# Splitting the GLA output gating of heads 0 to 2 between VectorE (RMS scaling) and GpSimd (gate multiply)

A Trainium2 kernel in raw Bass, reviewed for correctness before it was run.

## The reference

~~~python
import math
import jax, jax.numpy as jnp
from jax import lax
import numpy as np
D_MODEL = 1024
BATCH = 1
SEQ = 1024
DEPTH = 2
DEC_BATCH = 8
DEC_SEQ = 1
PAST_LEN = 2048
PAGE_SIZE = 128
N_A = DEPTH // 2
N_B = DEPTH - N_A
GLA_HEADS = 4
GLA_DK = D_MODEL // 2 // GLA_HEADS
GLA_DV = (3 * D_MODEL // 4) // GLA_HEADS
GLA_QK = GLA_HEADS * GLA_DK
GLA_V = GLA_HEADS * GLA_DV
GLA_RANK = 16
GLA_TAU = 16.0
GLA_CHUNK = 64
HEAD_DIM = 64
DIL_KV_HEADS = 4
DIL_PAIRS = ((128, 1), (512, 4), (2048, 16))
N_GROUPS = len(DIL_PAIRS)
WIN_MAX = max(w for w, _ in DIL_PAIRS)
B_Q = N_GROUPS * DIL_KV_HEADS * HEAD_DIM
B_KV = DIL_KV_HEADS * HEAD_DIM
MEM_TOKENS = 256
MEM_HEADS = 4
MEM_Q = MEM_HEADS * HEAD_DIM
A_SPLITS = [GLA_QK, 2 * GLA_QK, 2 * GLA_QK + GLA_V, 2 * GLA_QK + 2 * GLA_V,
            2 * GLA_QK + 2 * GLA_V + GLA_RANK]
A_IN = 2 * GLA_QK + 2 * GLA_V + GLA_RANK + MEM_Q
A_OUT = GLA_V + MEM_Q
B_IN = B_Q + MEM_Q
B_OUT = B_KV + MEM_Q
D_FF = -(-8 * D_MODEL // (3 * 256)) * 256
ROPE_THETA = 10000.0
EPS = 1e-6
ATTN_SCALE = HEAD_DIM ** -0.5
kernel_name = "yoco_gla_dilated_window_decoder_step"
def rms_norm(x, g):
    xf = x.astype(jnp.float32)
    y = xf * lax.rsqrt(jnp.mean(xf * xf, axis=-1, keepdims=True) + EPS)
    return (y * g.astype(jnp.float32)).astype(x.dtype)
def rope(x, pos):
    half = x.shape[-1] // 2
    inv = ROPE_THETA ** (-jnp.arange(half, dtype=jnp.float32) / half)
    ang = pos.astype(jnp.float32)[:, None] * inv[None, :]
    cos = jnp.cos(ang)[None, :, None, :]
    sin = jnp.sin(ang)[None, :, None, :]
    xf = x.astype(jnp.float32)
    x1, x2 = xf[..., :half], xf[..., half:]
    return jnp.concatenate([x1 * cos - x2 * sin, x2 * cos + x1 * sin], axis=-1).astype(x.dtype)
def swiglu(x, w_gu, w_down):
    g, u = jnp.split(x @ w_gu, 2, axis=-1)
    return (jax.nn.silu(g) * u) @ w_down
def gla_chunked(q, k, v, log_a, h0):
    Bn, T, H, DK = q.shape
    DV = v.shape[-1]
    C = GLA_CHUNK if T >= GLA_CHUNK else T
    pad = (-T) % C
    q, k, v, log_a = [t.astype(jnp.float32) for t in (q, k, v, log_a)]
    if pad:
        pw = ((0, 0), (0, pad), (0, 0), (0, 0))
        q, k, v, log_a = [jnp.pad(t, pw) for t in (q, k, v, log_a)]
    nc = (T + pad) // C
    def to_chunks(t):
        return jnp.moveaxis(t.reshape(Bn, nc, C, *t.shape[2:]), 1, 0)
    causal = jnp.asarray(np.tril(np.ones((C, C), dtype=bool)))[None, :, :, None, None]
    def step(h, inp):
        qc, kc, vc, ac = inp
        b = jnp.cumsum(ac, axis=1)
        diff = b[:, :, None] - b[:, None, :]
        decay = jnp.exp(jnp.where(causal, diff, -jnp.inf))
        scores = jnp.einsum('bihd,bjhd,bijhd->bhij', qc, kc, decay)
        o = (jnp.einsum('bhij,bjhe->bihe', scores, vc)
             + jnp.einsum('bihd,bhde->bihe', qc * jnp.exp(b), h))
        b_last = b[:, -1]
        k_dec = kc * jnp.exp(b_last[:, None] - b)
        h_new = jnp.exp(b_last)[..., None] * h + jnp.einsum('bjhd,bjhe->bhde', k_dec, vc)
        return h_new, o
    h_T, o = lax.scan(step, h0.astype(jnp.float32), tuple(to_chunks(t) for t in (q, k, v, log_a)))
    o = jnp.moveaxis(o, 0, 1).reshape(Bn, nc * C, H, DV)[:, :T]
    return o, h_T.astype(h0.dtype)
def dilated_band_attn(q, k, v, dil, n_keys):
    Bn, S, H, Dh = q.shape
    n = n_keys
    L = S // dil
    nb = -(-L // n)
    Lp = nb * n
    def resid(t):
        t = jnp.swapaxes(t.reshape(Bn, L, dil, H, Dh), 1, 2)
        t = jnp.pad(t, ((0, 0), (0, 0), (0, Lp - L), (0, 0), (0, 0)))
        return t.reshape(Bn, dil, nb, n, H, Dh)
    qb, kb, vb = resid(q), resid(k), resid(v)
    def with_prev(t):
        prev = jnp.pad(t, ((0, 0), (0, 0), (1, 0), (0, 0), (0, 0), (0, 0)))[:, :, :-1]
        return jnp.concatenate([prev, t], axis=3)
    kk, vv = with_prev(kb), with_prev(vb)
    i = np.arange(n)[:, None]
    j = np.arange(2 * n)[None, :]
    dist = i + n - j
    local = (dist >= 0) & (dist <= n)
    blk = np.arange(nb)[:, None, None]
    valid = jnp.asarray(local[None] & ~((blk == 0) & (j[None] < n)))
    s = jnp.einsum('brnqhd,brnkhd->brnhqk', qb, kk, preferred_element_type=jnp.float32) * ATTN_SCALE
    s = jnp.where(valid[None, None, :, None], s, -jnp.inf)
    m = jnp.max(s, axis=-1, keepdims=True)
    p = jnp.exp(s - m)
    l = jnp.sum(p, axis=-1)
    o = jnp.einsum('brnhqk,brnkhd->brnqhd', p, vv.astype(jnp.float32))
    o = o / jnp.swapaxes(l, 3, 4)[..., None]
    lse = jnp.swapaxes(m[..., 0] + jnp.log(l), 3, 4)
    def back(t):
        t = t.reshape(Bn, dil, Lp, *t.shape[4:])[:, :, :L]
        t = jnp.swapaxes(t, 1, 2)
        return t.reshape(Bn, S, *t.shape[3:])
    return back(o), back(lse)
def dilated_gather_attn(q, kbuf, vbuf, dil, n_keys):
    T = q.shape[1]
    Lb = kbuf.shape[1] - T
    idx = Lb + np.arange(T)[:, None] - dil * np.arange(n_keys + 1)[None, :]
    valid = jnp.asarray(idx >= 0)
    idx = np.maximum(idx, 0)
    kg = kbuf[:, idx]
    vg = vbuf[:, idx]
    s = jnp.einsum('bthd,btjhd->bthj', q, kg, preferred_element_type=jnp.float32) * ATTN_SCALE
    s = jnp.where(valid[None, :, None, :], s, -jnp.inf)
    m = jnp.max(s, axis=-1, keepdims=True)
    p = jnp.exp(s - m)
    l = jnp.sum(p, axis=-1)
    o = jnp.einsum('bthj,btjhd->bthd', p, vg.astype(jnp.float32)) / l[..., None]
    return o, m[..., 0] + jnp.log(l)
def mem_kv(mem, g_norm, w_mem_kv, g_mk):
    Bn, M, _ = mem.shape
    mk, mv = jnp.split(rms_norm(mem, g_norm) @ w_mem_kv, 2, axis=-1)
    mk = rms_norm(mk.reshape(Bn, M, MEM_HEADS, HEAD_DIM), g_mk)
    return mk, mv.reshape(Bn, M, MEM_HEADS, HEAD_DIM)
def mem_attend(mq, g_mq, mk, mv):
    Bn, T, _ = mq.shape
    q = rms_norm(mq.reshape(Bn, T, MEM_HEADS, HEAD_DIM), g_mq)
    s = jnp.einsum('bthd,bmhd->bhtm', q, mk, preferred_element_type=jnp.float32) * ATTN_SCALE
    p = jax.nn.softmax(s, axis=-1)
    o = jnp.einsum('bhtm,bmhd->bthd', p, mv.astype(jnp.float32))
    return o.reshape(Bn, T, MEM_Q)
def shared_kv(h, kv_norm, w_kv, g_k, pos):
    Bn, T, _ = h.shape
    k, v = jnp.split(rms_norm(h, kv_norm) @ w_kv, 2, axis=-1)
    k = rope(rms_norm(k.reshape(Bn, T, DIL_KV_HEADS, HEAD_DIM), g_k), pos)
    return k, v.reshape(Bn, T, DIL_KV_HEADS, HEAD_DIM)
def trunk(x, pos, gla_h0, mem_k, mem_v, win_k, win_v,
          norm1, norm2, a_w_in, a_w_gate2, a_b_gate, a_g_onorm, a_w_out,
          kv_norm, w_kv, g_k, b_w_in, b_g_q, b_w_out, g_mem_q, w_ffn_gu, w_ffn_down):
    Bn, T, _ = x.shape
    h = x
    gla_states = []
    k_sh = v_sh = kbuf = vbuf = None
    for li in range(DEPTH):
        hn = rms_norm(h, norm1[li])
        if li < N_A:
            q, k, v, g, glr, mq = jnp.split(hn @ a_w_in[li], A_SPLITS, axis=-1)
            log_a = jax.nn.log_sigmoid((glr @ a_w_gate2[li] + a_b_gate[li]).astype(jnp.float32)) / GLA_TAU
            o, h_T = gla_chunked(
                (q * GLA_DK ** -0.5).reshape(Bn, T, GLA_HEADS, GLA_DK),
                k.reshape(Bn, T, GLA_HEADS, GLA_DK),
                v.reshape(Bn, T, GLA_HEADS, GLA_DV),
                log_a.reshape(Bn, T, GLA_HEADS, GLA_DK),
                gla_h0[li])
            gla_states.append(h_T)
            o = rms_norm(o, a_g_onorm[li]).astype(h.dtype) * jax.nn.silu(g.reshape(Bn, T, GLA_HEADS, GLA_DV))
            tok = o.reshape(Bn, T, GLA_V)
            w_out = a_w_out[li]
        else:
            bi = li - N_A
            qd, mq = jnp.split(hn @ b_w_in[bi], [B_Q], axis=-1)
            qd = rope(rms_norm(qd.reshape(Bn, T, N_GROUPS * DIL_KV_HEADS, HEAD_DIM), b_g_q[bi]), pos)
            qd = qd.reshape(Bn, T, N_GROUPS, DIL_KV_HEADS, HEAD_DIM)
            outs, lses = [], []
            for gi, (win, dil) in enumerate(DIL_PAIRS):
                if win_k is None:
                    o_g, l_g = dilated_band_attn(qd[:, :, gi], k_sh, v_sh, dil, win // dil)
                else:
                    o_g, l_g = dilated_gather_attn(qd[:, :, gi], kbuf, vbuf, dil, win // dil)
                outs.append(o_g)
                lses.append(l_g)
            wts = jax.nn.softmax(jnp.stack(lses, 0), axis=0)
            o = jnp.einsum('gbth,gbthd->bthd', wts, jnp.stack(outs, 0))
            tok = o.reshape(Bn, T, B_KV).astype(h.dtype)
            w_out = b_w_out[bi]
        mem_o = mem_attend(mq, g_mem_q[li], mem_k[li], mem_v[li]).astype(h.dtype)
        h = h + jnp.concatenate([tok, mem_o], axis=-1) @ w_out
        h = h + swiglu(rms_norm(h, norm2[li]), w_ffn_gu[li], w_ffn_down[li])
        if li == N_A - 1:
            k_sh, v_sh = shared_kv(h, kv_norm, w_kv, g_k, pos)
            if win_k is not None:
                kbuf = jnp.concatenate([win_k, k_sh.astype(win_k.dtype)], axis=1)
                vbuf = jnp.concatenate([win_v, v_sh.astype(win_v.dtype)], axis=1)
    return h, jnp.stack(gla_states, 0), k_sh, v_sh
def setup_inputs(seed: int = 0) -> dict:
    key = jax.random.key(seed)
    ks = iter(jax.random.split(key, 32))
    def nrm(shape, scale):
        return jax.random.normal(next(ks), shape, jnp.float32) * scale
    def gain(shape):
        return 1.0 + nrm(shape, 0.05)
    win_rows = min(WIN_MAX, PAST_LEN)
    return {
        "x_prompt": nrm((BATCH, SEQ, D_MODEL), 1.0),
        "x_sample": nrm((DEC_BATCH, DEC_SEQ, D_MODEL), 1.0),
        "state_gla": nrm((N_A, DEC_BATCH, GLA_HEADS, GLA_DK, GLA_DV), 0.5),
        "cache_win_k": nrm((DEC_BATCH, win_rows, DIL_KV_HEADS, HEAD_DIM), 1.0),
        "cache_win_v": nrm((DEC_BATCH, win_rows, DIL_KV_HEADS, HEAD_DIM), 1.0),
        "cache_mem_k": nrm((DEPTH, DEC_BATCH, MEM_TOKENS, MEM_HEADS, HEAD_DIM), 1.0),
        "cache_mem_v": nrm((DEPTH, DEC_BATCH, MEM_TOKENS, MEM_HEADS, HEAD_DIM), 1.0),
        "mem_prompt": nrm((BATCH, MEM_TOKENS, D_MODEL), 1.0),
        "norm1": gain((DEPTH, D_MODEL)),
        "norm2": gain((DEPTH, D_MODEL)),
        "a_w_in": nrm((N_A, D_MODEL, A_IN), D_MODEL ** -0.5),
        "a_w_gate2": nrm((N_A, GLA_RANK, GLA_QK), GLA_RANK ** -0.5),
        "a_b_gate": nrm((N_A, GLA_QK), 0.1),
        "a_g_onorm": gain((N_A, GLA_DV)),
        "a_w_out": nrm((N_A, A_OUT, D_MODEL), A_OUT ** -0.5),
        "kv_norm": gain((D_MODEL,)),
        "w_kv": nrm((D_MODEL, 2 * B_KV), D_MODEL ** -0.5),
        "g_k": gain((HEAD_DIM,)),
        "b_w_in": nrm((N_B, D_MODEL, B_IN), D_MODEL ** -0.5),
        "b_g_q": gain((N_B, HEAD_DIM)),
        "b_w_out": nrm((N_B, B_OUT, D_MODEL), B_OUT ** -0.5),
        "mem_norm": gain((DEPTH, D_MODEL)),
        "w_mem_kv": nrm((DEPTH, D_MODEL, 2 * MEM_Q), D_MODEL ** -0.5),
        "g_mem_q": gain((DEPTH, HEAD_DIM)),
        "g_mem_k": gain((DEPTH, HEAD_DIM)),
        "w_ffn_gu": nrm((DEPTH, D_MODEL, 2 * D_FF), D_MODEL ** -0.5),
        "w_ffn_down": nrm((DEPTH, D_FF, D_MODEL), D_FF ** -0.5),
    }
def reference(x_prompt, x_sample, state_gla, cache_win_k, cache_win_v, cache_mem_k, cache_mem_v,
              mem_prompt, norm1, norm2, a_w_in, a_w_gate2, a_b_gate, a_g_onorm, a_w_out,
              kv_norm, w_kv, g_k, b_w_in, b_g_q, b_w_out, mem_norm, w_mem_kv, g_mem_q, g_mem_k,
              w_ffn_gu, w_ffn_down):
    weights = (norm1, norm2, a_w_in, a_w_gate2, a_b_gate, a_g_onorm, a_w_out,
               kv_norm, w_kv, g_k, b_w_in, b_g_q, b_w_out, g_mem_q, w_ffn_gu, w_ffn_down)
    mks, mvs = [], []
    for li in range(DEPTH):
        mk, mv = mem_kv(mem_prompt, mem_norm[li], w_mem_kv[li], g_mem_k[li])
        mks.append(mk)
        mvs.append(mv)
    mem_k_p = jnp.stack(mks, 0)
    mem_v_p = jnp.stack(mvs, 0)
    h0_p = jnp.zeros((N_A, x_prompt.shape[0], GLA_HEADS, GLA_DK, GLA_DV), x_prompt.dtype)
    pos_p = jnp.arange(x_prompt.shape[1], dtype=jnp.int32)
    y_prompt, gla_p, k_p, v_p = trunk(x_prompt, pos_p, h0_p, mem_k_p, mem_v_p, None, None, *weights)
    keep = min(WIN_MAX, x_prompt.shape[1])
    win_k_p = k_p[:, -keep:]
    win_v_p = v_p[:, -keep:]
    pos_s = PAST_LEN + jnp.arange(x_sample.shape[1], dtype=jnp.int32)
    y_sample, gla_s, k_s, v_s = trunk(x_sample, pos_s, state_gla, cache_mem_k, cache_mem_v,
                                      cache_win_k, cache_win_v, *weights)
    return (y_prompt, y_sample, gla_p, gla_s, win_k_p, win_v_p, k_s, v_s, mem_k_p, mem_v_p)
_drawn_inputs = setup_inputs
def setup_inputs(seed=0):
    import zlib
    import numpy as np
    out = dict(_drawn_inputs(seed))
    spreads = {}
    factors = {'b_g_q': 8.0, 'g_mem_q': 8.0}
    for name, (base, spread) in spreads.items():
        noise = np.random.default_rng([zlib.crc32(name.encode()), seed]).standard_normal(out[name].shape)
        drawn = base * np.exp(spread * noise) if base else spread * noise
        out[name] = __import__('jax').numpy.asarray(drawn.astype(out[name].dtype))
    for name, factor in factors.items():
        out[name] = (out[name] * factor).astype(out[name].dtype)
    return out
~~~

## The kernel before

This version passed the check below.

Parts that the change does not touch are left out, as marked.

~~~python
from contextlib import ExitStack
import numpy as np
import concourse.bass as bass
from concourse import mybir
F32 = mybir.dt.float32
F32R = mybir.dt.float32r
BF16 = mybir.dt.bfloat16
U8 = mybir.dt.uint8
ACT = mybir.ActivationFunctionType
ALU = mybir.AluOpType
AX = mybir.AxisListType
P = 128
D = 1024
KT = D // P
SEQ, NB = 1024, 8
T = SEQ + NB
CH = T // 3
NCH = 3
MEM = 256
HD = 64
H = 4
DV = 192
NBLK = SEQ // P
FF = 2816
JFF = FF // (2 * P)
EPS = 1e-6
WSLOT = 3
NSTAGE = 5
NWIN = 129
GROUPS = ((P, 1), (512, 4), (2048, 16))
A_M, A_R, A_Q, A_K, A_V, A_G = range(0, 2), (2,), range(3, 7), range(7, 11), range(11, 17), range(17, 23)
NA_IN = 23
B_M, B_K, B_Q, B_V = range(0, 2), range(2, 4), range(4, 10), range(10, 12)
NB_IN = 12
NB_NORM = 30
U_MEM = 0
U_AIN = U_MEM + 8
U_AOUT = U_AIN + NA_IN
U_FFA = U_AOUT + KT
U_KV = U_FFA + 6 * JFF
U_BOUT = U_KV + NB_IN
U_FFB = U_BOUT + 4
NUNIT = U_FFB + 6 * JFF
G_N1, G_N2, G_KV, G_MN = 0, 16, 32, 40
G_MQ, G_MK, G_Q, G_K, G_ON, G_BIAS = 56, 58, 60, 61, 62, 64
NG = 68
def chunk(c):
    return slice(c * CH, (c + 1) * CH)
NCST = 776
# ... lines 50 to 82 left out
W_STEPS = [(2, range(0, 4), 0, False), (2, range(4, 8), 0, False),
           (0, range(0, 4), 0, False), (0, range(1, 4), 1, True), (1, range(0, 4), 0, False),
           (0, range(4, 8), 0, False), (0, range(4, 8), 1, True), (1, range(4, 8), 0, False), (1, range(4, 8), 4, True)]
W_HALF = (5, 9)
MAX_ORDER = [(0, 0), (1, 0), (0, 1), (0, 2), (1, 1), (1, 2)]
NW = len(W_STEPS)
def trunk_program(nc, x_d, mem_d, w_d, cst_d, lvl_d, tri_d, gain_d, gate2_d, rope_d, state_d,
# ... lines 90 to 92 left out
    with ctx:
        def at(name, shape, offset, dt=F32):
            return nc.alloc_sbuf_tensor_at(name, shape, dt, offset=offset)
        def bank(i):
            return ctx.enter_context(nc.psum_tensor(f"bank{i}", [P, 512], F32))
        def sem(name):
            return ctx.enter_context(nc.semaphore(name))
        ROW = T * 4
        O_W = 16512
# ... lines 102 to 104 left out
        O_X = O_W + 36864
        x_hi = at("x_hi", [P, KT, T], O_X, F32R)
        x_lo = at("x_lo", [P, KT, T], O_X + KT * ROW, F32R)
        O_H = O_X + 2 * KT * ROW
        h = at("h", [P, KT, T], O_H)
        O_C = O_H + KT * ROW
# ... lines 111 to 121 left out
        O_L = O_C + 18144
# ... lines 123 to 132 left out
        O_V = O_L + 8 * ROW
# ... lines 134 to 187 left out
        O_S = O_X + 63744
# ... lines 189 to 192 left out
        O_WS = O_W + 12288
# ... lines 194 to 208 left out
        g_spill = nc.dram_tensor("g_spill", [P, 6, T], F32, kind="Internal").ap()
        h_spill = nc.dram_tensor("h_spill", [P, KT, T], F32, kind="Internal").ap()
# ... lines 211 to 257 left out
        HN_MK, HN_MQA = 0, 4
        HEAD_A = ([(mk_raw[:, i // 2, i % 2], G_MK + i // 2, mk_t[:, i // 2, i % 2]) for i in range(4)]
                  + [(mq_a[:, i % 2, chunk(i // 2)], G_MQ, mq_a[:, i % 2, chunk(i // 2)]) for i in range(2 * NCH)])
        STEPS_A, STEPS_B, STEPS_AO = steps_of(NA_IN), steps_of(NB_IN), steps_of(KT)
        MEM_TURN = range(6, 10)
        STEPS_BO = [(t, c) for t in range(KT) for c in range(NCH)]
# ... lines 264 to 271 left out
        STAGED = [(t, c) for t, c in STEPS_B if t in B_Q[2:]]
# ... lines 273 to 276 left out
        HEAD_B = [(place_b(t, c), dest_b(t)[1], c) for t, c in STEPS_B[:NB_NORM]]
        ROPE_B = [i for i, (t, c) in enumerate(STEPS_B[:NB_NORM]) if t not in B_M]
        ROPE_STAGED = [ROPE_B.index(STEPS_B.index(tc)) for tc in STAGED]
        ROPE_K = 6
        HN_B = 10
        MEM_AT = ([12 + 3 * i for i in range(NBLK)], [6 + 3 * i for i in range(NBLK)])
        GATE_STEP = MEM_AT[0][-1] + 7
        MM_AIN = 0
        MM_AOUT = MM_AIN + 2 * NA_IN
        MM_FFA = MM_AOUT + 2 * KT
        MM_FF = 4 * 2 + 23
        MM_KV = MM_FFA + MM_FF * JFF
        MM_BOUT = MM_KV + 2 * NB_IN
        MM_FFB = MM_BOUT + 20
        EV_KV = 8 + 3 * NA_IN
        EV_END = EV_KV + 3 * NB_IN
        NLEV = 7
        SMP_PE, SMP_DVE, SMP_ACT, CV_AT = (33, 35), (12, 34, 35), (34, 35), 33
# ... lines 295 to 298 left out
        NSTEP = NLEV + 2
        SP_ROWS, SP_KEYS_CLEAR, SP_KEYS, SP_QUERIES_CLEAR, SP_QUERIES = 1, 2, 4, 5, 7
        SX_VALUES, SX_KEYS, SX_OUTS = 1, 2, 3
        SK_VALUES, SK_KEYS = 2, 4
        TAU = 16.0
# ... lines 304 to 306 left out
        HK = KT // 2
        halves_of = (slice(0, HD), slice(HD, P))
        def norm_half(n, half):
            return 2 * n + half
        def tile_ready(eng, mm0, u0, t, c):
# ... lines 312 to 317 left out
        def _(sp):
# ... lines 319 to 330 left out
            def gates_in(hh):
                half = slice(HD * (hh % 2), HD * (hh % 2) + HD)
                rows = g_rows[hh // 3]
                sp.dma_start(rows[:, 0], g_spill[:, hh]).then_inc(s_gland, 16)
                sp.dma_start(rows[half, 1], g_spill[half, 4 + hh // 2]).then_inc(s_gland, 16)
            sp.wait_ge(s_dpok, 1)
            sp.dma_start(st_ring[:, 0], state_d[0]).then_inc(s_sin, 16)
# ... lines 338 to 342 left out
            sp.dma_start(st_ring[:, 1], state_d[1]).then_inc(s_sin, 16)
            sp.wait_ge(s_y, 1)
            gates_in(1)
            sp.wait_ge(s_sn, 8)
# ... lines 347 to 349 left out
            sp.dma_start(st_ring[:, 0], state_d[2]).then_inc(s_sin, 16)
            sp.wait_ge(s_y, 2)
            gates_in(2)
            sp.wait_ge(s_sn, 16)
# ... lines 354 to 366 left out
            for u in range(NUNIT // WSLOT * WSLOT, NUNIT):
                sp.wait_ge(s_wlo, u + 1 - WSLOT)
                sp.dma_start(w_raw[:, u % WSLOT], w_d[u]).then_inc(s_w[u % WSLOT], 16)
        @block.gpsimd
        def _(pool):
            def split(s, landed, made, used):
                pool.wait_ge(s_w[s], landed)
                if used is not None:
                    pool.wait_ge(s_wused, used)
                nc.gpsimd.tensor_tensor(w_hi[:, s], w_raw[:, s], zero[:].broadcast_to([P, 1024]), ALU.add).then_inc(s_whi, 1)
                pool.wait_ge(s_whi, made)
                nc.gpsimd.tensor_tensor(w_lo[:, s], w_raw[:, s], w_hi[:, s].bitcast(F32), ALU.subtract).then_inc(s_wlo, 1)
            pool.wait_ge(s_gain, 16)
            nc.gpsimd.memset(zero[:], 0.0).then_inc(s_zero, 1)
            pool.wait_ge(s_zero, 1)
            for s in range(WSLOT):
                split(s, 16, s + 1, None)
            def split_unit(u):
                split(u % WSLOT, 16 * (u // WSLOT + 1), u + 1, u + 1 - WSLOT)
            G_GLA = (U_AOUT - 1) // WSLOT
            with pool.Fori(1, G_GLA) as g:
                for s in range(WSLOT):
                    split(s, 16 * g + 16, WSLOT * g + (s + 1), WSLOT * g + (s + 1 - WSLOT))
            split_unit(U_AOUT - 1)
            pool.wait_ge(s_wused, U_AIN + NA_IN)
            nc.gpsimd.tensor_copy(sel8[:].rearrange("p (j r) -> p j r", j=4), ident[0:NB, :].rearrange("p (r j) -> p j r", j=4)).then_inc(s_prep, 1)
            nc.gpsimd.memset(k_wide[:], 0.0).then_inc(s_prep, 1)
            def widened(wide, rows):
                for m in range(2):
                    v = wide[:]
                    nc.gpsimd.tensor_copy(bass.AP(v.tensor, v.offset + P * m + m, [[2 * P * H, P], [2 * P, H], [32, 4]]),
                                          rows[:, :, SEQ + 4 * m:SEQ + 4 * m + 4]).then_inc(s_prep, 1)
            for hh in range(H):
                b_cum = b_cums[hh % 2]
                for l in range(NSTEP):
                    n = NSTEP * hh + l
                    if l == NLEV:
                        continue
                    if l == 0:
                        pool.wait_ge(s_bc, NBLK * (hh + 1))
                    if hh == 0 and l == 2:
                        pool.wait_ge(s_prep, SP_KEYS_CLEAR)
                        widened(k_wide, k_a)
                    if hh == 1 and l == 0:
                        pool.wait_ge(s_dpok, 1)
                        nc.gpsimd.memset(q_one[:], 0.0).then_inc(s_prep, 1)
                    if hh == 1 and l == 1:
                        pool.wait_ge(s_prep, SP_QUERIES_CLEAR)
                        widened(q_one, q_a)
                    if n >= 3:
                        pool.wait_ge(s_mu, n - 2)
                    if l < NLEV:
                        s = 2 ** l
                        lo_, hi_ = halves(b_cum[:], s)
                        dlo, dhi = halves(dec[:, n % 3], s)
                        ref = lo_[:, :, s - 1:s].broadcast_to(list(lo_.shape))
                        nc.gpsimd.tensor_tensor(dlo, ref, lo_, ALU.subtract)
                        nc.gpsimd.tensor_tensor(dhi, hi_, ref, ALU.subtract).then_inc(s_df, 1)
                    else:
                        v = b_cum[:].rearrange("p (n s) -> p n s", s=P)
                        nc.gpsimd.tensor_tensor(dec[:, n % 3].rearrange("p (n s) -> p n s", s=P), v[:, :, P - 1:P].broadcast_to([P, NBLK, P]), v,
                                                ALU.subtract).then_inc(s_df, 1)
            pool.wait_ge(s_sn, 8 * H)
            pool.wait_ge(s_sout, 16 * H)
            pool.wait_ge(s_so, H)
            pool.wait_ge(s_sx, SX_OUTS)
            for u in range(U_AOUT, U_AOUT + 2):
                split_unit(u)
            with pool.Fori((U_AOUT + 2) // WSLOT, U_KV // WSLOT) as g:
                for s in range(WSLOT):
                    split(s, 16 * g + 16, WSLOT * g + (s + 1), WSLOT * g + (s + 1 - WSLOT))
            for t in range(NB_IN):
                u = U_KV + t
                g0 = G_KV if t in B_K or t in B_V else G_N1 + KT
                pool.wait_ge(s_w[u % WSLOT], 16 * (u // WSLOT + 1))
                rows = w_raw[:, u % WSLOT].rearrange("p (k m) -> p k m", k=KT)
                nc.gpsimd.tensor_tensor(rows, rows, gain[:, g0:g0 + KT].unsqueeze(2).broadcast_to([P, KT, P]), ALU.mult).then_inc(s_wg, 1)
                pool.wait_ge(s_wg, t + 1)
                split(u % WSLOT, 16 * (u // WSLOT + 1), u + 1, u + 1 - WSLOT)
            pool.wait_ge(s_wused, U_KV + NB_IN)
            pool.wait_ge(s_rok, ROPE_K)
            for t in range(2):
                nc.gpsimd.tensor_copy(kp[:, 0, t].rearrange("p (n r m) -> p n r m", n=2, r=4),
                                      k_b[:, t, 0:SEQ].rearrange("p (n m r) -> p n r m", n=2, r=4)).then_inc(s_kp, 1)
            for t in range(2):
                nc.gpsimd.tensor_copy(kp[:, 1, t].rearrange("p (c m) -> p c m", c=8),
                                      k_b[:, t, 0:SEQ].rearrange("p (m c) -> p c m", c=8)).then_inc(s_kp, 1)
            nc.gpsimd.memset(pw_blk[:], 0.0).then_inc(s_wpz, 1)
            nc.gpsimd.memset(v3[:].rearrange("p g n (t x e) -> p (g n t) x e", t=2, e=HD)[:, :, 1], 1.0).then_inc(s_ones3, 1)
            with pool.Fori((U_KV + NB_IN) // WSLOT, NUNIT // WSLOT) as g:
                for s in range(WSLOT):
                    split(s, 16 * g + 16, WSLOT * g + (s + 1), WSLOT * g + (s + 1 - WSLOT))
            for u in range(NUNIT // WSLOT * WSLOT, NUNIT):
                split(u % WSLOT, 16 * (u // WSLOT + 1), u + 1, u + 1 - WSLOT)
        @block.tensor
        def _(pe):
            def product(out, parts, middle=None):
                n = len(parts)
                for i, (wh, wl, xh, xl) in enumerate(parts):
                    if middle and i == n // 2:
                        pe.wait_ge(*middle)
                    pe.matmul(out, wh, xh, start=(i == 0), stop=False)
                    pe.matmul(out, wh, xl, start=False, stop=False)
                    mm = pe.matmul(out, wl, xh, start=False, stop=(i == n - 1))
                return mm
            def tile_parts(s, cols, nk=KT, base=0, row=0):
                def w(t, k):
                    return t[:, s, base + k * P:base + (k + 1) * P]
# ... lines 475 to 665 left out
            def out_sums(hh, b):
# ... lines 667 to 677 left out
                pe.matmul(bk[:], ones, o_sq[:, 0, cols], start=True, stop=False)
                pe.matmul(bk[:], ones[half], o_sq[half, 1, cols], start=False, stop=True).then_inc(s_osum, 1)
            def sample_values():
                pe.wait_ge(s_prep, SP_ROWS)
# ... lines 682 to 773 left out
            def swiglu(L, norm, u0, ev0, next_norm):
                for c in range(NCH):
                    norm_sum(norm + c, 1, CH)
                pe.wait_ge(*ev0)
                def step(j, first=False, last=False):
                    order = [(q, c) for q in range(4) for c in range(NCH)]
                    if first:
                        order = [(q, c) for c in range(NCH) for q in range(2)] + order[6:]
                    for q, c in order:
                        s = (u0 + q) % WSLOT
                        if c == 0 or first:
                            pe.wait_ge(s_wlo, u0 + q + 1 if first else 6 * j + (u0 + q + 1))
                        middle = None
                        if first and q < 2:
                            pe.wait_ge(s_lo, norm_half(norm + c, 0))
                            middle = s_lo, norm_half(norm + c, 1)
                        if q >= 2:
                            sem_, at_ = ((s_sil, s_hid)[q % 2], 6 * JFF * L + c + 1)
                            pe.wait_ge(sem_, at_ if first else 6 * j + at_)
                        elif not first:
                            pe.wait_ge(s_down, 24 * j + (24 * JFF * L - 6 + 3 * q + c + 1))
                        mm = product(banks[3 * (q % 2) + c][:, 0:CH], tile_parts(s, chunk(c)), middle)
                        mm.then_inc(s_mm if c < NCH - 1 else s_wused, 1)
                    sd = [(u0 + 4) % WSLOT, (u0 + 5) % WSLOT]
                    pe.wait_ge(s_wlo, u0 + 6 if first else 6 * j + (u0 + 6))
                    for c in range(NCH):
                        at_ = 6 * JFF * L + 3 + c + 1
                        pe.wait_ge(s_hlo, at_ if first else 6 * j + at_)
                        for m in range(KT):
                            n = KT * c + m
                            if n < 6:
                                sem_, at_ = (s_sil if n < 3 else s_hid, 6 * JFF * L + 3 + n % 3 + 1)
                                pe.wait_ge(sem_, at_ if first else 6 * j + at_)
                            else:
                                at_ = 24 * JFF * L + n - 5
                                pe.wait_ge(s_down, at_ if first else 24 * j + at_)
                            cols = slice(m * P, (m + 1) * P)
                            mm = product(banks[n % 6][:, 0:CH], [(w_hi[:, sd[f], cols], w_lo[:, sd[f], cols], hid_hi[:, f, chunk(c)],
# ... lines 812 to 1011 left out
        def _(act):
# ... lines 1013 to 1031 left out
            def norm_hi(n, dst):
                for half in range(2):
                    act.wait_ge(s_xt, norm_half(n, half))
                    k = slice(HK * half, HK * (half + 1))
                    nc.scalar.activation(dst[:, k], xt[:, k], ACT.Copy).then_inc(s_hi, 1)
# ... lines 1037 to 1091 left out
            def mem_samples(L, part):
                bk, dp, dst4, p_blk = mem_bk, dps[L], dst4s[L], p_blks[L]
                if part == 0:
                    act.wait_ge(s_dnb, 2 * L + 2)
                    nc.scalar.activation(dp[:], bk, ACT.Exp, scale=HD ** -0.5, bias=dst4[:, 1:2], accum_out=dst4[:, 2:3]).then_inc(s_dpe, 1)
                if part == 1:
                    act.wait_ge(s_dpt, L + 1)
# ... lines 1099 to 1184 left out
            def outs_kept(hh):
# ... lines 1186 to 1190 left out
                for b in range(2):
                    cols = slice(512 * b, 512 * b + 512)
                    nc.scalar.activation(o_sq[:, 0, cols], banks[4 + b][:], ACT.Square)
                    nc.scalar.activation(o_sq[half, 1, cols], banks[6 + b][half], ACT.Square).then_inc(s_osq, 1)
                    nc.scalar.activation(o_a[:, hh, cols], banks[4 + b][:], ACT.Copy, scale=gain[:, G_ON:G_ON + 1]).then_inc(s_oe, 1)
                    nc.scalar.activation(o_a[half, 4 + hh // 2, cols], banks[6 + b][half], ACT.Copy, scale=gain[half, G_ON + 1:G_ON + 2]).then_inc(s_oe, 1)
            def out_logs(hh, b):
                act.wait_ge(s_osum, 2 * hh + b + 1)
                if hh >= 1 and b == 0:
                    act.wait_ge(s_y, hh)
                bk = banks[2 + b] if hh == H - 1 else banks[4 + 3 * (1 - b)]
                nc.scalar.activation(o_rss[hh // 3][:, 512 * b:512 * b + 512], bk[:], ACT.Ln, scale=1.0 / DV, bias=EPS).then_inc(s_oln, 1)
# ... lines 1203 to 1266 left out
            act.wait_ge(s_ss, NSTEP * H)
            act.wait_ge(s_y, H - 1)
            mix_hi(slice(6, 8), every, mq_a[:])
            act.wait_ge(s_sy, 1)
# ... lines 1271 to 1282 left out
            for c in range(NCH):
                act.wait_ge(s_y, H - 1 + (1 if c == 0 else 2))
                nc.scalar.activation(x_hi[:, 3:6:2, chunk(c)], o_a[:, 3:6:2, chunk(c)], ACT.Copy).then_inc(s_chi, 1)
                if c == 0:
                    act.wait_ge(s_clo, 3)
# ... lines 1288 to 1303 left out
            def swiglu(L, norm, u0, mm0):
                norm_after_residual(norm)
                def step(j, first=False):
                    def at_(base, k):
                        return base if first else k * j + base
                    for f in range(2):
                        for c in range(NCH):
                            if c < NCH - 1:
                                act.wait_ge(s_mm, at_(mm0 + (2 * c + 1 if first and f == 0 else 4 * f + c + 1), MM_FF))
                            else:
                                act.wait_ge(s_wused, at_(u0 + 2 * f + 1, 6))
# ... lines 1315 to 1386 left out
            for i in range(12):
                g, b = i // 4, i % 4
                act.wait_ge(s_v3t, i + 1)
                nc.scalar.activation(v3[:, g, 2 * b:2 * b + 2].rearrange("p n (t x e) -> p (n t) x e", t=2, e=HD)[:, :, 0::2],
                                     banks[4 + i % 2][:].rearrange("p (n x e) -> p n x e", n=4, e=HD), ACT.Copy).then_inc(s_v3, 1)
            def sums_copied(pair, b):
                act.wait_ge(s_wo, NW * pair + W_HALF[b])
# ... lines 1394 to 1399 left out
            for i in range(2 * NW):
# ... lines 1401 to 1405 left out
                for x in range(2):
                    nc.scalar.activation(pw[:, i % 2, x, 0:n], banks[2 * (i % 2) + x][:, 0:n * P].rearrange("p (n m) -> p n m", n=n), ACT.Exp,
                                         scale=HD ** -0.5).then_inc(s_we, 1)
                if i == 2:
                    act.wait_ge(s_dok, 1)
# ... lines 1411 to 1427 left out
        def _(dve):
# ... lines 1429 to 1443 left out
            def norm_lo(n, dst, hi, src):
                for half in range(2 if n else 1):
                    k = slice(HK * half, HK * (half + 1)) if n else slice(0, KT)
                    dve.wait_ge(s_hi, norm_half(n, half) if n else 1)
                    nc.vector.tensor_tensor(dst[:, k], src[:, k], hi[:, k].bitcast(F32), ALU.subtract).then_inc(s_lo, 1)
            def apply_chunk(n, c, g0, rs):
# ... lines 1450 to 1454 left out
            def head_apply(i, src, g, dst):
                dve.wait_ge(s_hrs, i + 1)
                nc.vector.scalar_tensor_tensor(out=dst, in0=src, scalar=gain[:, g:g + 1], in1=rstd[:, i % 2, 0:src.shape[1]],
                                               op0=ALU.mult, op1=ALU.mult).then_inc(s_hn, 1)
            dve.wait_ge(s_gain, 16)
            dve.wait_ge(s_mem, 16)
# ... lines 1461 to 1464 left out
            dve.wait_ge(s_mh0, 1)
            nc.vector.tensor_tensor(x_lo[:, :, first], mem_xt[:, 0], x_hi[:, :, first].bitcast(F32), ALU.subtract).then_inc(s_ml0, 1)
            norm_lo(0, x_lo[:, :, second], x_hi[:, :, second], mem_xt[:, 1])
            for c in range(NCH):
# ... lines 1469 to 1476 left out
            def mem_attention(L, mq, n):
                if n in MEM_AT[L]:
# ... lines 1479 to 1486 left out
                    dve.wait_ge(s_mx, 2 * a + 2)
                    nc.vector.tensor_scalar(nbias, nmax, HD ** -0.5, None, ALU.mult).then_inc(s_nb, 1)
                if n - 1 in MEM_AT[L]:
                    a = NBLK * L + MEM_AT[L].index(n - 1)
# ... lines 1491 to 1502 left out
            def cumulate(hh):
# ... lines 1504 to 1509 left out
                for b in range(NBLK):
                    cols = slice(b * P, (b + 1) * P)
                    nc.vector.tensor_tensor_scan(b_cums[hh % 2][:, cols], ones, z[:, cols], 0.0, ALU.mult, ALU.add).then_inc(s_bc, 1)
            for n in range(3 * NA_IN):
                if 1 <= n <= len(HEAD_A):
# ... lines 1515 to 1533 left out
            def mem_samples(L, mq, part):
# ... lines 1535 to 1544 left out
                if part == 1:
                    dve.wait_ge(s_dsc, L + 1)
                    nc.vector.tensor_reduce(dst4[:, 0:1], bk, AX.X, ALU.max, negate=True).then_inc(s_dnb, 1)
                    dve.wait_ge(s_dnb, 2 * L + 1)
                    nc.vector.tensor_scalar(dst4[:, 1:2], dst4[:, 0:1], HD ** -0.5, None, ALU.mult).then_inc(s_dnb, 1)
                if part == 2:
                    dve.wait_ge(s_dpe, L + 1)
                    nc.vector.reciprocal(dst4[:, 3:4], dst4[:, 2:3]).then_inc(s_dra, 1)
                    dve.wait_ge(s_dra, L + 1)
                    nc.vector.tensor_scalar(dp[:], dp[:], dst4[:, 3:4], None, ALU.mult).then_inc(s_dpn, 1)
                if part == 3:
                    dve.wait_ge(s_dpo, 2 * L + 1)
                    nc.vector.tensor_tensor(dp[:], bk, smp_head.rearrange("p t m -> p (t m)"), ALU.mult).then_inc(s_dpn, 1)
                if part == 4:
                    dve.wait_ge(s_dpo, 2 * L + 2)
# ... lines 1560 to 1565 left out
            def decayed(hh, l):
                n = NSTEP * hh + l
                dve.wait_ge(s_ex, n + 1)
                if l == NLEV:
                    dve.wait_ge(*((s_go, hh) if hh >= 1 else (s_dpo, 1)))
                    nc.vector.tensor_tensor(q_dec[:], q_a[:, hh, 0:SEQ], dec[:, n % 3], ALU.mult).then_inc(s_mu, 1)
                    return
                if n >= 2:
                    dve.wait_ge(s_ss, n - 1)
                if l == NLEV + 1:
                    nc.vector.tensor_tensor(dqk[:, n % 2], k_a[:, hh, 0:SEQ], dec[:, n % 3], ALU.mult).then_inc(s_mu, 1)
                    return
                s = 2 ** l
                elo, ehi = halves(dec[:, n % 3], s)
                xlo, xhi = halves(dqk[:, n % 2], s)
                nc.vector.tensor_tensor(xlo, halves(k_a[:, hh, 0:SEQ], s)[0], elo, ALU.mult)
                nc.vector.tensor_tensor(xhi, halves(q_a[:, hh, 0:SEQ], s)[1], ehi, ALU.mult).then_inc(s_mu, 1)
            def keep(hh, l):
                n = NSTEP * hh + l
# ... lines 1585 to 1587 left out
                if l == 0:
                    dve.wait_ge(s_sz, 2)
                    dve.wait_ge(s_lvl, 1)
                if NBLK * hh + l >= 1:
                    dve.wait_ge(s_cp, NBLK * hh + l)
                if l < NLEV:
                    s = 2 ** l
                    for b in range(2):
                        into = s_accs[hh % 2][:, 4 * b:4 * b + 4].rearrange("p b (n h s) -> p b n h s", h=2, s=s)[:, :, :, 1]
                        mask = halves(lvl[:, l], s)[1].unsqueeze(1).broadcast_to(list(into.shape))
                        scores = banks[2 * (n % 2) + b][:].rearrange("p (b n h s) -> p b n h s", b=4, h=2, s=s)[:, :, :, 1]
                        op = nc.vector.copy_predicated(into, mask, scores)
                    op.then_inc(s_cp, 1)
                    return
                for b in range(2):
                    op = nc.vector.copy_predicated(s_accs[hh % 2][:, 4 * b:4 * b + 4], lvl[:, l:l + 1].broadcast_to([P, 4, P]),
                                                   banks[2 * (n % 2) + b][:].rearrange("p (j m) -> p j m", j=4))
                op.then_inc(s_cp, 1)
            def states(hh):
                for b in range(NBLK):
                    dve.wait_ge(s_kv, NBLK * hh + 2 * (b // 2) + 2)
                    up = banks[4 + b // 2][:, (b % 2) * DV:(b % 2 + 1) * DV]
                    if b == 0:
                        if hh >= 1:
                            dve.wait_ge(s_gst, 16 * hh)
                            dve.wait_ge(s_go, hh)
                        nc.vector.tensor_copy(st[:, 0], up).then_inc(s_st, 1)
                        dve.wait_ge(s_be, hh + 1)
                    else:
                        dve.wait_ge(s_st, NBLK * hh + b)
                        nc.vector.scalar_tensor_tensor(out=st[:, b], in0=st[:, b - 1], scalar=b_end[:, b:b + 1], in1=up,
                                                       op0=ALU.mult, op1=ALU.add).then_inc(s_st, 1)
            def sample_states(r, part):
                dve.wait_ge(s_su, r + 1)
                if part == 0:
                    dve.wait_ge(s_sin, 16 * max(r + 1, 2))
                    dve.wait_ge(s_as, r + 1)
                for b in range(4 * part, 4 * part + 4):
                    nc.vector.scalar_tensor_tensor(out=st_ring[:, r % 2, b], in0=st_ring[:, r % 2, b], scalar=a_smp[:, r, b:b + 1],
                                                   in1=banks[4 + b % 4][:, (b // 4) * DV:(b // 4 + 1) * DV],
                                                   op0=ALU.mult, op1=ALU.add).then_inc(s_sn, 1)
            def out_gated(hh, cols):
                half = slice(HD * (hh % 2), HD * (hh % 2) + HD)
                rs, rows = o_rss[hh // 3], g_rows[hh // 3]
                dve.wait_ge(s_ors, 2 * hh + (1 if cols.stop == 512 else 2))
                dve.wait_ge(s_gland, 32 * (hh + 1))
                pieces = ((o_a[:, hh, cols], rs[:, cols], rows[:, 0, cols]), (o_a[half, 4 + hh // 2, cols], rs[half, cols], rows[half, 1, cols]))
                for x, r, g in pieces:
                    nc.vector.tensor_tensor(x, x, r, ALU.mult).then_inc(s_onm, 1)
                first = 2 * hh if hh < H - 1 else 2 * hh + 2 * (cols.start // 512)
                for i, (x, r, g) in enumerate(pieces):
                    dve.wait_ge(s_onm, first + i + 1)
                    op = nc.vector.tensor_tensor(x, x, g, ALU.mult)
                op.then_inc(s_y, 1)
            mem_samples(0, mq_a, 0)
            for hh in range(H):
                for l in range(NSTEP):
                    decayed(hh, l)
                    if l == 6 and hh + 1 < H:
                        cumulate(hh + 1)
                    if hh == 0 and l in (3, 4, 7, 8):
                        mem_samples(0, mq_a, {3: 1, 4: 2, 7: 3, 8: 4}[l])
                    h0, l0 = divmod(NSTEP * hh + l - 2, NSTEP)
                    if h0 >= 0 and l0 <= NLEV:
                        keep(h0, l0)
                    if l == 1 and hh >= 1:
                        states(hh - 1)
                    if 1 <= hh < H - 1:
                        if l == 7:
                            out_gated(hh - 1, slice(0, SEQ))
                            sample_states(hh - 1, 0)
                        if l == 8:
                            sample_states(hh - 1, 1)
                    if hh == H - 1:
                        if l in (5, 7):
                            sample_states(l // 2, 0)
                            sample_states(l // 2, 1)
                        if l == 6:
                            out_gated(hh - 1, slice(0, SEQ))
            keep(H - 1, NLEV)
            states(H - 1)
            dve.wait_ge(s_sx, SX_OUTS)
            dve.wait_ge(s_gsmp, 16)
            for rows, bk, g0 in ((slice(0, 4), banks[0], G_ON), (slice(4, 6), banks[1], G_ON + 1)):
                n = rows.stop - rows.start
                for j in range(4):
                    op = nc.vector.scalar_tensor_tensor(out=o_a[:, rows, SEQ + j:T:4], in0=bk[:, 0:n * P].rearrange("p (n m) -> p n m", n=n)[:, :, 32 * j:32 * j + 2],
                                                        scalar=gain[:, g0:g0 + 1], in1=g_smp[:, rows, j::4], op0=ALU.mult, op1=ALU.mult)
            op.then_inc(s_sy, 1)
            def mix_lo(rows, cols, src):
                nc.vector.tensor_tensor(x_lo[:, rows, cols], src, x_hi[:, rows, cols].bitcast(F32), ALU.subtract).then_inc(s_clo, 1)
            every = slice(0, T)
            dve.wait_ge(s_chi, 2)
            mix_lo(slice(0, 3), every, o_a[:, 0:3])
            dve.wait_ge(s_chi, 3)
            dve.wait_ge(s_go, H)
            mix_lo(slice(4, 5), every, o_a[:, 4:5])
            dve.wait_ge(s_gst, 16 * H)
            mix_lo(slice(6, 8), every, mq_a[:])
            for c in range(NCH):
                if c < 2:
                    out_gated(H - 1, slice(512 * c, 512 * c + 512))
                dve.wait_ge(s_chi, NCH + c + 1)
                mix_lo(slice(3, 6, 2), chunk(c), o_a[:, 3:6:2, chunk(c)])
            def add_residual(order, mm0, u0, per_unit, n0):
                L = n0 // 24
# ... lines 1694 to 1713 left out
            def swiglu(L, norm, g0, u0, mm0, last_norm):
                for c in range(NCH):
                    apply_chunk(norm + c, c, g0, rstd)
                    lo_chunk(norm + c, c)
                def step(j, first=False, last=False):
                    def at_(base, k):
                        return base if first else k * j + base
                    for f in range(2):
                        for c in range(NCH + 1):
                            if c < NCH:
                                i = 6 * JFF * L + 3 * f + c
                                dve.wait_ge(s_sil, at_(i + 1, 6))
                                if c < NCH - 1:
                                    dve.wait_ge(s_mm, at_(mm0 + (2 * c + 2 if first and f == 0 else 4 * f + 2 + c + 1), MM_FF))
                                else:
                                    dve.wait_ge(s_wused, at_(u0 + 2 * f + 2, 6))
                                if i >= 3 or not first:
                                    dve.wait_ge(s_hlo, at_(i - 2, 6))
                                nc.vector.tensor_tensor(hid[:, c], sil[:, c], banks[3 + c][:, 0:CH], ALU.mult).then_inc(s_hid, 1)
                            if c >= 1:
                                i = 6 * JFF * L + 3 * f + c - 1
# ... lines 1735 to 1754 left out
            def wide_apply(n, c):
                dve.wait_ge(s_lo, norm_half(n - 1, 1))
                dve.wait_ge(s_rs, n + 1)
                for half in range(2):
                    k = slice(HK * half, HK * (half + 1))
                    nc.vector.tensor_tensor(xt[:, k], h[:, k, chunk(c)], rstd_b[:, n % 2:n % 2 + 1].broadcast_to([P, HK, CH]), ALU.mult).then_inc(s_xt, 1)
            def norm_in_last_step(n):
                if n == KT + 3:
# ... lines 1763 to 1773 left out
            for n in range(3 * NB_IN):
# ... lines 1775 to 1781 left out
                if n - 2 in ROPE_B:
# ... lines 1783 to 1785 left out
                    dve.wait_ge(s_rsw, i + 1)
                    nc.vector.tensor_tensor(x, x, rope[:, 0, chunk(c)], ALU.mult).then_inc(s_rc, 1)
                    nc.vector.tensor_tensor(turned, turned, rope[:, 1, chunk(c)], ALU.mult).then_inc(s_rs_, 1)
                    dve.wait_ge(s_rc, i + 1)
                    dve.wait_ge(s_rs_, i + 1)
# ... lines 1791 to 1826 left out
            def window_samples(part):
                if part == 0:
                    dve.wait_ge(s_d1, 1)
                    nc.vector.tensor_reduce(wst[:, 0:1], banks[6][:, 0:3 * NWIN], AX.X, ALU.max, negate=True).then_inc(s_db, 1)
                    dve.wait_ge(s_db, 1)
                    nc.vector.tensor_scalar(wst[:, 1:2], wst[:, 0:1], HD ** -0.5, None, ALU.mult).then_inc(s_db, 1)
                if part == 1:
                    dve.wait_ge(s_de, 1)
                    nc.vector.reciprocal(wst[:, 3:4], wst[:, 2:3]).then_inc(s_dr, 1)
                    dve.wait_ge(s_dr, 1)
                    nc.vector.tensor_scalar(pd[:], pd[:], wst[:, 3:4], None, ALU.mult).then_inc(s_dp, 1)
                    dve.wait_ge(s_dp, 1)
                    nc.vector.tensor_reduce(wst[:, 4:5], pd[:, :, P], AX.X, ALU.add).then_inc(s_dpn_, 1)
                    dve.wait_ge(s_dpn_, 1)
                    nc.vector.tensor_scalar(wst[:, 8:16], smp_col, wst[:, 4:5], None, ALU.mult).then_inc(s_dn, 1)
                if part == 2:
                    dve.wait_ge(s_dnb_, 1)
                    nc.vector.tensor_tensor(v_new[:], banks[6][:, 384:384 + 2 * NB].rearrange("p (t b) -> p t b", t=2), v_b[:, :, SEQ:T],
                                            ALU.mult).then_inc(s_dvn, 1)
                if part == 3:
                    dve.wait_ge(s_do, 1)
                    nc.vector.tensor_tensor(w_own[:], banks[6][:, 0:256], smp_head.rearrange("p t m -> p (t m)"), ALU.mult).then_inc(s_dp, 1)
                    dve.wait_ge(s_dvn, 1)
                    dve.wait_ge(s_do, 2)
# ... lines 1851 to 1877 left out
            dve.wait_ge(s_mr, 6)
            nc.vector.tensor_scalar(nm_row[:], m_row[:], -1.0, None, ALU.mult).then_inc(s_nm, 1)
            window_samples(3)
            def mix_split(c):
# ... lines 1882 to 1884 left out
            def scaled(pair, b):
# ... lines 1886 to 1901 left out
                else:
                    dve.wait_ge(s_woc, 2 * n + 2)
                    nc.vector.tensor_tensor(tok_b[:, pair, cols], o_sb[:, cols], o_rl[:, cols], ALU.mult).then_inc(s_wod, 1)
            for pair in range(2):
                for b in range(2):
# ... lines 1907 to 1913 left out
_OUTS = [("y", (P, KT, T)), ("gstate", (H, P, DV)), ("sstate", (H, P, NB, DV)), ("kwin", (P, 2, T)), ("vwin", (P, 2, T)),
         ("mk", (P, 2, 2, MEM)), ("mv", (P, 2, 2, MEM))]
_E_ORDER = np.concatenate([np.arange(hh * DV, hh * DV + P) for hh in range(H)]
# ... lines 1917 to 1957 left out
def kernel(x_prompt, x_sample, state_gla, cache_win_k, cache_win_v, cache_mem_k, cache_mem_v, mem_prompt,
# ... lines 1959 to 1983 left out
    two = lambda v: np.tile(v, 2)[:, None]
# ... lines 1985 to 1997 left out
    args = [nc.dram_tensor(n, v.shape, mybir.dt.from_np(v.dtype), kind="ExternalInput").ap() for n, v in arrays.items()]
    args += [nc.dram_tensor(f"out_{n}", s, F32, kind="ExternalOutput").ap() for n, s in _OUTS]
# ... lines 2000 to 2011 left out
~~~

## The change

The change takes load off VectorE in the GLA phase. For heads 0 to 2, VectorE now only multiplies each head's output by its reciprocal RMS and signals `s_onm`. GpSimd multiplies by the silu gate rows, after it has issued the decay differences of the following head, and signals `s_y`. Head 3 keeps both multiplies on VectorE because it lies on the path to the output projection.

~~~diff
--- before.py
+++ after.py
@@ -425,8 +425,17 @@
                     else:
                         v = b_cum[:].rearrange("p (n s) -> p n s", s=P)
                         nc.gpsimd.tensor_tensor(dec[:, n % 3].rearrange("p (n s) -> p n s", s=P), v[:, :, P - 1:P].broadcast_to([P, NBLK, P]), v,
                                                 ALU.subtract).then_inc(s_df, 1)
+                if hh >= 1:
+                    half = slice(HD * ((hh - 1) % 2), HD * ((hh - 1) % 2) + HD)
+                    prompt = slice(0, SEQ)
+                    pool.wait_ge(s_gland, 32 * hh)
+                    pool.wait_ge(s_onm, 2 * hh)
+                    x = o_a[:, hh - 1, prompt]
+                    nc.gpsimd.tensor_tensor(x, x, g_rows[0][:, 0, prompt], ALU.mult)
+                    x = o_a[half, 4 + (hh - 1) // 2, prompt]
+                    nc.gpsimd.tensor_tensor(x, x, g_rows[0][half, 1, prompt], ALU.mult).then_inc(s_y, 1)
             pool.wait_ge(s_sn, 8 * H)
             pool.wait_ge(s_sout, 16 * H)
             pool.wait_ge(s_so, H)
             pool.wait_ge(s_sx, SX_OUTS)
@@ -1629,13 +1638,16 @@
             def out_gated(hh, cols):
                 half = slice(HD * (hh % 2), HD * (hh % 2) + HD)
                 rs, rows = o_rss[hh // 3], g_rows[hh // 3]
                 dve.wait_ge(s_ors, 2 * hh + (1 if cols.stop == 512 else 2))
-                dve.wait_ge(s_gland, 32 * (hh + 1))
+                if hh == H - 1:
+                    dve.wait_ge(s_gland, 32 * (hh + 1))
                 pieces = ((o_a[:, hh, cols], rs[:, cols], rows[:, 0, cols]), (o_a[half, 4 + hh // 2, cols], rs[half, cols], rows[half, 1, cols]))
                 for x, r, g in pieces:
                     nc.vector.tensor_tensor(x, x, r, ALU.mult).then_inc(s_onm, 1)
-                first = 2 * hh if hh < H - 1 else 2 * hh + 2 * (cols.start // 512)
+                if hh < H - 1:
+                    return
+                first = 2 * hh + 2 * (cols.start // 512)
                 for i, (x, r, g) in enumerate(pieces):
                     dve.wait_ge(s_onm, first + i + 1)
                     op = nc.vector.tensor_tensor(x, x, g, ALU.mult)
                 op.then_inc(s_y, 1)
~~~

## The check

The check is the build for the chip, then a run in the instruction-level simulator with its race detector on. The run must end, and the outputs must be finite and agree with the reference within bounds. The ways it can end:

A. it passes
B. a data race: two accesses to the same memory (SBUF, PSUM or DRAM) that nothing orders, a PSUM bank conflict among them
C. a semaphore race: a wait that different increments can meet, or an increment or clear that is not ordered with a wait and can change what the wait sees
D. deadlock or hang: instructions wait on each other for ever, whether the build finds the cycle, the simulator stops, or the run times out
E. NaN or inf turns up in an output or on the way
F. wrong values: finite, but they differ from the reference by more than the check allows
G. a read of memory that was never written or still holds another tile's data, or an access out of bounds
H. the build refuses the kernel: no space, an operand or instruction that the hardware rules do not allow, or a check of the builder such as low-precision accumulation
I. the chip stops the program with an error

## The review, before the run

**Counts.**
- `out_gated` gives `s_onm` two increments per head, so heads 0 to hh-1 give 2·hh. That equals `pool.wait_ge(s_onm, 2 * hh)`.
- Head 3 keeps `first` = 6, then 8, so its waits are 7, 8, 9 and 10, as before.
- `s_y` reaches 1, 2 and 3 from GpSimd, then 4 and 5 from VectorE. The totals for SP and ScalarE are unchanged.

**Two engines on `s_y`.** VectorE's fourth increment must not meet a wait for 3.
- VectorE's gating of head 3 needs `s_ors` 7. That comes after `out_logs(3, 0)`, which waits `s_y` ≥ 3.
- It also follows `dve.wait_ge(s_chi, 2)`, and the visible ScalarE order puts those copies behind `act.wait_ge(s_y, H - 1)`.
- The fourth increment is therefore ordered behind GpSimd's third.

**`o_a`.**
- VectorE's scaling reaches GpSimd through `s_onm`.
- ScalarE reads rows 0 to 2 and row 4 behind `s_y` ≥ 3. VectorE's `mix_lo` reads them behind `s_chi`, so GpSimd's writes come first.
- Row 5 holds heads 2 and 3 on different partition halves, and is read behind `s_y` 4 and 5.
- The sample writes take columns from SEQ up, while GpSimd takes 0 to SEQ. The two are now on different engines, but the bytes are disjoint.

**`o_rss[0]`.** ScalarE overwrites it for the next head behind `s_y` ≥ hh. GpSimd gives that only after `s_onm`, so VectorE's reads have ended.

**`g_rows[0]`.**
- SP refills it behind `s_y` 1 and 2.
- The increment is on the second GpSimd multiply only. The existing `dlo`/`dhi` pair relies on the same in-order completion before `s_df`.

**Deadlock.**
- Gating follows the whole `l` loop, so every difference of head hh is already issued.
- VectorE reaches `out_gated(hh - 1)` at step 7 (step 6 for the last head), which needs no differences of head hh+1.
- ScalarE's `out_logs(hh, 0)` wait is for a gate that GpSimd issues before it starts head hh+1's differences.
- SP's waits for 1 and 2 happen later than before. `state_d[2]` and `state_d[3]` are consumed only in head 3, so they still arrive.
- The remaining risk is a hidden ScalarE order that puts an exponential of head hh+1 before the reciprocal RMS of head hh-1. The step numbers make that unlikely.

**Operands.** All are fp32 in SBUF, with no PSUM on GpSimd. The half slices start at 0 or 64 on every operand. Row `4 + (hh - 1) // 2` and the half index match `gates_in`. The arithmetic is the same fp32 multiply.

**Least trusted place: `s_gland` at 96.**
- Head 2's wait used to stand in VectorE's stream, before `sample_states(3, …)` takes `s_sn` to 32. It now stands in GpSimd's stream.
- The call `gates_in(3)` is not shown. It fills `g_rows[1]`, so it does not need `s_y` 3 for buffer reuse.
- The Trainium skill's DMA page says that DMAs in flight on one semaphore can fill each other's count. `16 * max(r + 1, 2)` shows the author allows for that.
- If SP issues `gates_in(3)` behind nothing that shows head 2's gate loads landed, GpSimd's wait for 96 could be met by 16 from head 2 and 16 from head 3. That would be a semaphore race.
- If SP waits for `s_gland` 96, or for something behind `s_y` 3, the wait stays exact.
- The visible code does not close this. The pattern of explicit waits before each earlier refill makes a safe order somewhat more likely.

Chances: A 0.53, B 0.08, C 0.25, D 0.07, E 0.01, F 0.03, G 0.01, H 0.01, I 0.01.

Forecast: A

## The result

The version failed with a data race.

~~~text
RaceCondition: Serialization hazard (Pool instruction with Q7 core 4 reading SBUF partitions 64-79 then Pool instruction with Q7 core 0 reading SBUF partitions 64-79): the earlier instruction is Pool instruction #123 and engine Pool is only synchronized with Pool instructions through #121 when the current instruction issues; two Q7 cores both reading, or both writing, the same 16 SBUF partitions at the same time can corrupt data and hang the Pool engine (seen on trn2 hardware). Make the Pool engine wait for the earlier instruction's completion before it issues the current one.
Earlier instruction:
I-420 :  PL TensorTensor wait:S[out_normed]>=4 out=[dt.float32@o_a_71_set+1032:[[6192, 128], [1, 1024]]] in=[dt.float32@o_a_71_set+1032:[[6192, 128], [1, 1024]], dt.float32@g_rows_119_set:[[2064, 128], [1, 1024]]] op=AluOpType.mult 
Current instruction:
I-421 :  PL TensorTensor out=[dt.float32@o_a_71_set+400416:[[6192, 64], [1, 1024]]] in=[dt.float32@o_a_71_set+400416:[[6192, 64], [1, 1024]], dt.float32@g_rows_119_set+133128:[[2064, 64], [1, 1024]]] op=AluOpType.mult  update:S[outs_gated]++1
~~~

## The repair

A later version passed the same check. Against the failing version:

~~~diff
--- before.py
+++ after.py
@@ -424,23 +424,25 @@
                         nc.gpsimd.tensor_tensor(dhi, hi_, ref, ALU.subtract).then_inc(s_df, 1)
                     else:
                         v = b_cum[:].rearrange("p (n s) -> p n s", s=P)
                         nc.gpsimd.tensor_tensor(dec[:, n % 3].rearrange("p (n s) -> p n s", s=P), v[:, :, P - 1:P].broadcast_to([P, NBLK, P]), v,
                                                 ALU.subtract).then_inc(s_df, 1)
                 if hh >= 1:
                     half = slice(HD * ((hh - 1) % 2), HD * ((hh - 1) % 2) + HD)
                     prompt = slice(0, SEQ)
                     pool.wait_ge(s_gland, 32 * hh)
-                    pool.wait_ge(s_onm, 2 * hh)
+                    pool.wait_ge(s_onm, 3 * hh - 1)
                     x = o_a[:, hh - 1, prompt]
-                    nc.gpsimd.tensor_tensor(x, x, g_rows[0][:, 0, prompt], ALU.mult)
+                    nc.gpsimd.tensor_tensor(x, x, g_rows[0][:, 0, prompt], ALU.mult).then_inc(s_onm, 1)
+                    pool.wait_ge(s_onm, 3 * hh)
                     x = o_a[half, 4 + (hh - 1) // 2, prompt]
                     nc.gpsimd.tensor_tensor(x, x, g_rows[0][half, 1, prompt], ALU.mult).then_inc(s_y, 1)
+                    pool.wait_ge(s_y, hh)
             pool.wait_ge(s_sn, 8 * H)
             pool.wait_ge(s_sout, 16 * H)
             pool.wait_ge(s_so, H)
             pool.wait_ge(s_sx, SX_OUTS)
             for u in range(U_AOUT, U_AOUT + 2):
                 split_unit(u)
             with pool.Fori((U_AOUT + 2) // WSLOT, U_KV // WSLOT) as g:
                 for s in range(WSLOT):
                     split(s, 16 * g + 16, WSLOT * g + (s + 1), WSLOT * g + (s + 1 - WSLOT))
@@ -1640,19 +1642,19 @@
                 rs, rows = o_rss[hh // 3], g_rows[hh // 3]
                 dve.wait_ge(s_ors, 2 * hh + (1 if cols.stop == 512 else 2))
                 if hh == H - 1:
                     dve.wait_ge(s_gland, 32 * (hh + 1))
                 pieces = ((o_a[:, hh, cols], rs[:, cols], rows[:, 0, cols]), (o_a[half, 4 + hh // 2, cols], rs[half, cols], rows[half, 1, cols]))
                 for x, r, g in pieces:
                     nc.vector.tensor_tensor(x, x, r, ALU.mult).then_inc(s_onm, 1)
                 if hh < H - 1:
                     return
-                first = 2 * hh + 2 * (cols.start // 512)
+                first = 3 * hh + 2 * (cols.start // 512)
                 for i, (x, r, g) in enumerate(pieces):
                     dve.wait_ge(s_onm, first + i + 1)
                     op = nc.vector.tensor_tensor(x, x, g, ALU.mult)
                 op.then_inc(s_y, 1)
             mem_samples(0, mq_a, 0)
             for hh in range(H):
                 for l in range(NSTEP):
                     decayed(hh, l)
                     if l == 6 and hh + 1 < H:
~~~

## Which parts matter

Each of these was run through the same check:

- only the part of the repair at lines 433 to 438 (from `pool.wait_ge(s_onm, 2 * hh)`) of the failing version: failed with a data race ("RaceCondition: Single-core race (core 0) / READ(o_a_71) without proper synchronization with prior op WRITE(o_a_71) which is DVE instruction #421, but this READ is only synchronized with DVE instructions through #417. / Prior Instruction I-12452 : DVE TensorTensor wait:S[gate_landed]>=128 out=[dt.float32@o_a_71_set+3096:[[6192, 128], [1, 512]]] in=[dt.float32@o_a_71_set+3096:[[6192, 128], [1, 512]], dt.float32@o_rs3_122_set:[[1024, 128], [1, 512]]] op=AluOpType.mult  update:S[out_normed]++1")
- only the part of the repair at lines 1649 to 1649 (from `first = 2 * hh + 2 * (cols.start // 512)`) of the failing version: failed with a data race, as before

## Why

**Which trip.** In the tool's I-420, the `o_a` offset is 1032, which is row 1, and the wait is `S[out_normed]>=4`. `pool.wait_ge(s_onm, 2 * hh)` gives 4 at `hh` = 2, so GpSimd is gating head 1. I-421 starts at 400416 = 64·6192 + 4·1032, which is partition 64, row 4. That matches `half` = `slice(64, 128)` and `4 + (hh - 1) // 2` = 4.

**The fault.** These two multiplies are issued back to back, and only the second carries an increment:

`nc.gpsimd.tensor_tensor(x, x, g_rows[0][:, 0, prompt], ALU.mult)`

`nc.gpsimd.tensor_tensor(x, x, g_rows[0][half, 1, prompt], ALU.mult).then_inc(s_y, 1)`

The first covers partitions 0 to 127, and the second covers 64 to 127. By the message, core 4 serves partitions 64-79 in the first and core 0 serves them in the second. The checker therefore counts cores from an instruction's start partition.

Core 0 may begin the second multiply once its share of the first is done, while core 4 is still on partitions 64-79. Nothing makes GpSimd wait for the first multiply. The bytes are disjoint (rows 1 and 4 of `o_a`, rows 0 and 1 of `g_rows`). The conflict is over partitions.

At `hh` = 1 and `hh` = 3, `half` is `slice(0, 64)`. Both multiplies then start at partition 0 and each core keeps its partitions, which fits the first report coming at `hh` = 2.

**The repair.**
- The first multiply now has `.then_inc(s_onm, 1)`, and `pool.wait_ge(s_onm, 3 * hh)` holds the second until it completes. This removes the reported pair. It is a real ordering by completion, as the message asks.
- `s_onm` now rises by three for each of heads 0 to 2, so the wait before the first multiply becomes `3 * hh - 1`: 2, 5 and 8.
- `pool.wait_ge(s_y, hh)` covers the opposite change. After the multiply that starts at 64, the next trip's differences run on all 128 partitions from 0. The waits before the first of them, on `s_bc` and `s_mu`, count VectorE's work and do not depend on this multiply. No run left out this line alone, so its need is an inference from the rule.
- `first = 3 * hh + 2 * (cols.start // 512)` does not touch the hazard. It keeps VectorE's head 3 waits in step with the new count. Three heads now leave `s_onm` at 9, head 3's scaling makes 10 and 11, then 12 and 13, and the waits become those numbers.

**What the part runs show.**
- Lines 433 to 438 alone got past the GpSimd hazard and failed with a race on `o_a` against VectorE's scaling write (the reading instruction is not printed). With `first` still 6, the wait for 7 was already met by the 9 earlier increments. The gate multiply could then read row 3 (offset 3096) before its scaling had finished.
- Line 1649 alone failed as before, since it leaves the GpSimd pair untouched. Had that hazard not stopped the run, head 3's first wait would be for 10 with only 8 increments possible, which is a hang (not run).

Both parts are needed, and only the first cures the reported fault.

**Not settled.** No run tells whether the waits are needed at `hh` = 3. A version that waits only around the multiply starting at partition 64 is not run.

## On a chip

Probably harmful: the tool message says that two Q7 cores both reading, or both writing, the same 16 partitions at once "can corrupt data and hang the Pool engine (seen on trn2 hardware)", and that sentence is the only ground for this pair. The Trainium skill's "GPSIMD Engine Reference" supports the missing barrier between consecutive Pool instructions, but its measured harm is a stale read after a write. It assigns core k to partitions 16k to 16k+15, so the start-partition mapping rests on the message alone.

## The review in hindsight

The review forecast A and gave B 0.08. The step that passed over the fault is: "The increment is on the second GpSimd multiply only. The existing `dlo`/`dhi` pair relies on the same in-order completion before `s_df`." It went by that pair and did not compare the partitions.

The `dlo` and `dhi` operands all cover 128 partitions from 0, so each core meets the same partitions twice. The new pair does not. The review did write "The half slices start at 0 or 64 on every operand", but used it only as an operand check.

Working out `half` at `hh` = 2 gives `slice(64, 128)` straight after a multiply over all partitions, with no wait between them. The GpSimd instructions shown in the kernel before the change all start at partition 0, so this was a new kind of access for that engine. The skill page's warning that consecutive Pool instructions are not a barrier between cores was reason to distrust the pair. That cores are counted from the start partition is known only from the tool message.

The place it trusted least, `s_gland` at 96, was not the fault: the repair leaves `pool.wait_ge(s_gland, 32 * hh)` unchanged and passes. Its `s_onm` arithmetic was right for the failing version.

## What to carry to other kernels

When work moves to GpSimd, compare each Pool instruction's start partition with those of the earlier Pool instructions that no wait has yet shown complete, not just the one directly before. If they differ and the partition ranges overlap, put a wait on the earlier one's completion semaphore between them, even when the bytes are disjoint, and check the way back to full-width instructions too. When such a wait needs a new increment on an existing semaphore, renumber every later wait on it: here the missing renumbering alone was a second data race.
